# A change to a kernel

A Trainium2 kernel in Tile. Each change is traced through the code before it is run; then its result is given, and at the end why.

## The inputs

From the reference program:

~~~python
D_MODEL = 1024
BATCH = 1
SEQ = 256
DEPTH = 2
GRID_W = 64
CTX_LEN = 256
N_EVEN = (DEPTH + 1) // 2
N_ODD = DEPTH // 2
EPS = 1e-6
POOL_WINDOWS = (2, 4, 8, 16)
POOL_GROUPS = len(POOL_WINDOWS)
POOL_GROUP_DIM = D_MODEL // 16
POOL_DIM = POOL_GROUPS * POOL_GROUP_DIM
HEAD_DIM = 128
N_Q_HEADS = 6
N_KV_HEADS = 2
Q_PER_KV = N_Q_HEADS // N_KV_HEADS
ATTN_DIM = N_Q_HEADS * HEAD_DIM
KV_DIM = N_KV_HEADS * HEAD_DIM
ROPE_THETA = 10000.0
Q_BLOCK = 128
MIX_WIDTH = POOL_DIM + ATTN_DIM
IN_A_WIDTH = POOL_DIM + ATTN_DIM + 2 * KV_DIM
D_INNER = 2 * D_MODEL
SSM_HEAD_DIM = 64
SSM_HEADS = D_INNER // SSM_HEAD_DIM
SSM_GROUPS = 4
HEADS_PER_GROUP = SSM_HEADS // SSM_GROUPS
D_STATE = 128
D_CONV = 4
SSD_CHUNK = 128
CONV_DIM = D_INNER + 2 * SSM_GROUPS * D_STATE
IN_C_WIDTH = D_INNER + CONV_DIM + 2 * SSM_HEADS
D_FF = 2816
FFN_CONV = 3
kernel_name = "hybrid_pool_attn_ssd_convffn_dit"
~~~

The reference program's inputs, by name, type and shape:

~~~text
x: float32 [1, 256, 1024]
c: float32 [1, 1024]
ctx: float32 [1, 256, 1024]
c_ctx: float32 [1024]
ada_w: float32 [2, 1024, 6144]
ada_b: float32 [2, 6144]
norm_w: float32 [2, 4, 1024]
attn_w_in: float32 [1, 1024, 1536]
pool_w: float32 [1, 4, 64, 64]
pool_scale: float32 [1, 256]
q_gain: float32 [1, 128]
k_gain: float32 [1, 128]
attn_w_out: float32 [1, 1024, 1024]
ssm_w_in: float32 [1, 1024, 5184]
ssm_conv_w: float32 [1, 3072, 4]
ssm_conv_b: float32 [1, 3072]
ssm_A_log: float32 [1, 2, 32]
ssm_dt_bias: float32 [1, 2, 32]
ssm_D: float32 [1, 32]
ssm_norm_w: float32 [1, 2048]
ssm_w_out: float32 [1, 2048, 1024]
ffn_w_up: float32 [2, 1024, 5632]
ffn_conv_w: float32 [2, 5632, 3]
ffn_conv_b: float32 [2, 5632]
ffn_w_down: float32 [2, 2816, 1024]
~~~

## The kernel

This version passes the check below. Parts that the changes do not touch are left out, as marked.

~~~python
from contextlib import ExitStack
import numpy as np
import concourse.bass as bass
import concourse.tile as tile
from concourse import mybir
from concourse._compat import with_exitstack
F32 = mybir.dt.float32
F32R = mybir.dt.float32r
AF = mybir.ActivationFunctionType
ALU = mybir.AluOpType
AX = mybir.AxisListType
PSUM = bass.MemoryType.PSUM
DRAM = bass.MemoryType.DRAM
P = 128
D = 1024
KD = 8
SEQ = 256
EPS = 1e-6
HD = 128
FF = 2816
KF = 22
LAT = (0, 1)
CTX = (2, 3)
class Lay:
    def __init__(self):
        self.at = {}
        self.n = 0
    def add(self, name, cols):
        self.at[name] = (self.n, cols)
        self.n += cols
def _layout(items):
    lay = Lay()
    for n, c in items:
        lay.add(n, c)
    return lay
L_ID = _layout([("ident", 128), ("cond", 16), ("nw00", 8), ("nw02", 8), ("nw10", 8), ("nw12", 8)])
L_AT = _layout([("cos", 256), ("sin", 256), ("qg", 128), ("qgs", 128), ("kg", 128), ("kgs", 128),
                ("psc", 2), ("poolw", 256)])
L_FF = _layout([("cw0", 132), ("cb0", 44), ("cw1", 132), ("cb1", 44)])
L_SS = _layout([("tri", 640), ("cw", 96), ("cb", 24), ("D", 16), ("nw", 16), ("dtb", 64), ("alog", 64)])
def host_arrays(inp):
# ... lines 42 to 44 left out
    def fm(v):
        return v.reshape(-1, P).T
    def bc(v):
        return np.broadcast_to(v.reshape(1, -1), (P, v.size))
    def up(w):
        n = w.shape[1] // P
        return np.ascontiguousarray(w.reshape(KD, P, n, P).transpose(2, 1, 0, 3).reshape(n, P, D))
    def mv(w):
        nk, nh = w.shape[0] // P, w.shape[1] // 512
        return np.ascontiguousarray(w.reshape(nk // 2, 2, P, nh, 512).transpose(3, 0, 2, 1, 4).reshape(nh, nk // 2, P, D))
# ... lines 55 to 97 left out
    col = np.tile(np.arange(64, dtype=f), rows)
# ... lines 99 to 124 left out
def tile_backbone(ctx: ExitStack, tc: tile.TileContext, ins, out, dbg=None):
    nc = tc.nc
    V, A, G, T = nc.vector, nc.scalar, nc.gpsimd, nc.tensor
    def in_order(*engines):
        return tc.manual_schedule(engines={e.engine for e in engines})
    keep = tc.keep_in_program_order
    dbg = dbg or {}
    cp = ctx.enter_context(tc.tile_pool(name="cp", bufs=1))
    wp = ctx.enter_context(tc.tile_pool(name="wp", bufs=4))
    hp = ctx.enter_context(tc.tile_pool(name="hp", bufs=1))
    rp = ctx.enter_context(tc.tile_pool(name="rp", bufs=5))
    tp = ctx.enter_context(tc.tile_pool(name="tp", bufs=14))
    sp = ctx.enter_context(tc.tile_pool(name="sp", bufs=4))
    pp = ctx.enter_context(tc.tile_pool(name="pp", bufs=5, space=PSUM))
    pa = ctx.enter_context(tc.tile_pool(name="pa", bufs=2, space=PSUM))
    dp = ctx.enter_context(tc.tile_pool(name="dp", bufs=2, space=DRAM))
    def bank():
        return pp.tile([P, 512], F32, tag="b", name="bank")
    def bank_c():
        return pa.tile([P, 512], F32, tag="c", bufs=1, name="bankc")
    def bank_a():
        return pa.tile([P, 512], F32, tag="a", bufs=2, name="banka")
    class Filler:
        def __init__(self):
            self.q = []
        def add(self, gen):
            self.q.append(gen)
        def step(self, us):
            while us > 0 and self.q:
                try:
                    us -= next(self.q[0])
                except StopIteration:
                    self.q.pop(0)
        def drain(self):
            self.step(1e9)
    fl = Filler()
    def big(shape, dt, name):
        return rp.tile(shape, dt, tag="r16", name=name)
    def tmp(shape, dt=F32, name="tmp"):
        return tp.tile(shape, dt, tag="t2", name=name)
    def tmq(shape, dt=F32):
        return tp.tile(shape, dt, tag="t1", bufs=6, name="tmq")
    pid = cp.tile([P, L_ID.n], F32, tag="pid", name="pid")
    nc.sync.dma_start(out=pid, in_=ins["pid"])
    def pidv(n):
        o, c = L_ID.at[n]
        return pid[:, o:o + c]
    ident = pidv("ident")
    X = []
    for t in range(4):
        X.append(cp.tile([P, D], F32, tag=f"x{t}", name=f"x{t}"))
    def load_x(t):
        nc.sync.dma_start(out=X[t], in_=ins["x" if t < 2 else "ctx"][(t % 2) * P:(t % 2 + 1) * P, :])
    load_x(0)
    load_x(1)
    mh = cp.tile([P, 8], F32, tag="mh", name="mh")
    G.memset(mh, -0.5)
    pff = cp.tile([P, L_FF.n], F32, tag="pff", name="pff")
    def ffv(n):
        o, c = L_FF.at[n]
        return pff[:, o:o + c]
    def wload(src):
        raw = wp.tile([P, D], F32, tag="wr", bufs=4, name="wr")
        nc.sync.dma_start(out=raw, in_=src)
        return raw
    def ada_raw():
        return wp.tile([P, D], F32, tag="wr", bufs=4, name="ar")
    def wsplit(src, dst=None, pin=False):
        raw = wload(src)
        hi = dst[0] if dst else wp.tile([P, D], F32R, tag="wh", bufs=4, name="wh")
        a = A.activation(out=hi, in_=raw, func=AF.Copy)
        if pin:
            keep(a)
        lo = dst[1] if dst else wp.tile([P, D], F32R, tag="wl", bufs=4, name="wl")
        V.tensor_tensor(out=lo, in0=raw, in1=hi.bitcast(F32), op=ALU.subtract)
        return hi, lo
    def mm3(ps, a, b, start, stop, pin=False):
        m = T.matmul(ps, a[0], b[0], start=start, stop=False)
        if pin:
            keep(m)
        T.matmul(ps, a[0], b[1], start=False, stop=False)
        T.matmul(ps, a[1], b[0], start=False, stop=stop)
    sc = cp.tile([P, KD, 2, 16], F32, tag="sc", name="sc")
    c2 = sp.tile([P, 2, KD], F32, tag="c2", bufs=1, name="c2")
    A.activation(out=c2, in_=pidv("cond").rearrange("p (s k) -> p s k", s=2), func=AF.Silu)
    V.tensor_copy(sc, c2.rearrange("p s k -> p k s").unsqueeze(3).to_broadcast([P, KD, 2, 16]))
    def ada_mm(ps, k, raws, o, n, last):
        for j in range(4):
            T.matmul(ps[32 * j:32 * j + 32, o:o + n], sc[:, k].rearrange("p a b -> p (a b)"), raws[j],
                     start=(k == 0), stop=last, skip_group_check=True, tile_position=(0, 32 * j))
    def ada_first(l):
        ps = bank_c()
        for half in range(2):
            more = big([P, 4, D], F32, "adaw")
            for k in range(KD):
                raw = more[:, k // 2] if k % 2 else ada_raw()
                src = ins["ada_w"][k * P:(k + 1) * P, 0:2 * D].rearrange("p (c f) -> p c f", c=2)
                nc.sync.dma_start(out=raw.rearrange("p (c f) -> p c f", c=2), in_=src[:, :, half * 512:half * 512 + 512])
                ada_mm(ps, k, [raw[:, j * 256:(j + 1) * 256] for j in range(4)], half * 256, 256, k == KD - 1)
                if k == KD - 2:
                    bt = tmp([P, 256])
                    nc.sync.dma_start(out=bt, in_=ins["ada_b"][0, :, half * 256:half * 256 + 256])
                yield 0.5
            sb = tmp([P, 256])
            V.tensor_tensor(out=sb, in0=ps[:, half * 256:half * 256 + 256], in1=bt, op=ALU.add)
            pt = (ps if half else bank()).rearrange("p (q c) -> p q c", q=4)
            for q in range(2):
                T.transpose(pt[:, q], sb[:, q * P:(q + 1) * P], ident)
            for s in range(2):
                if half == 0:
                    mod_tile(f"S{l}a{s}")
                    mod_tile(f"G{l}a{s}")
                col = lambda c0: pt[:, 0:2, c0:c0 + 33:32].rearrange("p q u -> p u q")
                kk = lambda t: t[:, 4 * half:4 * half + 4].rearrange("p (u q) -> p u q", u=2)
                V.tensor_copy(kk(mods[f"S{l}a{s}"]), col(16 * s))
                V.scalar_tensor_tensor(out=kk(mods[f"G{l}a{s}"]), in0=col(64 + 16 * s), scalar=1.0, in1=kk(pidv(f"nw{l}0")),
                                       op0=ALU.add, op1=ALU.mult)
            yield 0.0
    def ada_sum(u, w):
        ps = bank_c()
        for k in range(0, KD, 2048 // (4 * w)):
            raws = [ada_raw() for _ in range(2)]
            for h in range(2):
                if w == 512:
                    src = ins["ada_w"][k * P:(k + 1) * P, u * 2048 + h * D:u * 2048 + (h + 1) * D]
                else:
                    src = ins["ada_w"][(k + h) * P:(k + h + 1) * P, u * 2048:u * 2048 + D]
                nc.sync.dma_start(out=raws[h], in_=src)
            if w == 512:
                ada_mm(ps, k, [raws[j // 2][:, (j % 2) * 512:(j % 2) * 512 + 512] for j in range(4)], 0, 512, k == KD - 1)
            else:
                for h in range(2):
                    ada_mm(ps, k + h, [raws[h][:, j * 256:j * 256 + 256] for j in range(4)], 0, 256, k + h == KD - 1)
            if k + 2048 // (4 * w) == KD:
                bt = tmp([P, w])
                nc.sync.dma_start(out=bt, in_=ins["ada_b"][u, :, 0:w])
            yield 0.95
        sb = tmp([P, w])
        V.tensor_tensor(out=sb, in0=ps[:, :w], in1=bt, op=ALU.add)
        yield 0.1
        pt = bank_c().rearrange("p (q c) -> p q c", q=4)
        for q in range(w // P):
            T.transpose(pt[:, q, :], sb[:, q * P:(q + 1) * P], ident)
        return sb, pt
    class Dots:
        ORDER = [(0, 0), (0, 1), (0, 2), (0, 3), (1, 0), (1, 1), (1, 2), (0, 4), (0, 5), (0, 6)]
        def __init__(self, pool):
            self.pool, self.gen, self.owed = pool, self.run(), -1.0
            self.cbs = {s: self.cond(s, hp.tile([P, D], F32, tag=f"gw{s}", bufs=1, name="gw")) for s in range(2)}
            self.pda = cp.tile([P, 80], F32, tag="pda", name="pda")
            nc.sync.dma_start(out=self.pda, in_=ins["pda"])
            self.gc = cp.tile([P, P], F32, tag="gc", name="gc")
            G.memset(self.gc, 0.0)
            self.late = []
        def cond(self, s, cb):
            keep(G.dma_start(out=cb, in_=ins["cc"][s].partition_broadcast(P)))
            return cb
        def wt(self):
            return self.pool.tile([P, D], F32, tag="wt", bufs=3, name="wt")
        def run(self):
            for s, p in self.ORDER:
                if p in (0, 4):
                    cb = self.cond(s, self.wt()) if p else self.cbs[s]
                    keep(A.activation(out=cb, in_=cb, func=AF.Silu))
                shift = {1: f"S1a{s}", 4: "S1f0"}.get(p)
                dst = mod_tile(shift) if shift else sp.tile([P, 8], F32, tag="dots", bufs=4, name="dots")
                for k in range(KD):
                    wt = self.wt()
                    keep(G.dma_start(out=wt, in_=ins["ada_wt"][p * KD + k]))
                    keep(V.tensor_tensor_reduce(out=wt, in0=wt, in1=cb, scale=1.0, scalar=self.pda[:, p * KD + k:p * KD + k + 1],
                                                op0=ALU.mult, op1=ALU.add, accum_out=dst[:, k:k + 1]))
                    if k == 3:
                        self.turn()
                    yield
                if p in (2, 5):
                    n, w = (f"G1a{s}", "nw10") if p == 2 else ("G1f0", "nw12")
                    V.scalar_tensor_tensor(out=mod_tile(n), in0=dst, scalar=1.0, in1=pidv(w), op0=ALU.add, op1=ALU.mult)
                elif not shift:
                    i, o, n = {0: (s, 56, f"0f{s}"), 3: (2, 64, "1a0"), 6: (3, 72, "1f0")}[p]
                    V.tensor_tensor(out=self.gc[:, 32 * i:32 * i + 8], in0=dst, in1=self.pda[:, o:o + 8], op=ALU.mult)
                    self.late.append((i, n))
        def turn(self):
            if not self.late:
                return
            pt = bank_c()[:, :P]
            T.transpose(pt, self.gc, ident)
            for i, n in self.late:
                r = slice(32 * i, 32 * i + 8)
                row = tmq([P, P])
                A.activation(out=row[r], in_=pt[r], func=AF.Copy)
                dt = dp.tile([8, P], F32, tag=f"gd{n}", bufs=1, name="gd")
                G.dma_start(out=dt, in_=row[r])
                gws[n] = dt
            self.late = []
        def step(self, n):
            self.owed += n
            while self.owed >= 1.0:
                self.owed -= 1.0
                next(self.gen, None)
        def drain(self):
            for _ in self.gen:
                pass
            self.turn()
    dots = []
    mods = {}
    def mod_tile(n):
        t = cp.tile([P, 8], F32, tag="m" + n, name="m" + n)
        mods[n] = t
        return t
    gws = {}
    def gate_rows(sb, streams, n):
        nr = tmp([P, 512])
        nc.sync.dma_start(out=nr[0:64], in_=ins["nrow0"])
        gt = tmp([P, 512])
        r = slice(0, 64)
        V.tensor_tensor(out=gt[r], in0=sb[r], in1=nr[r], op=ALU.mult)
        for s in streams:
            dt = dp.tile([2, 512], F32, tag=f"gd{n}{s}", bufs=1, name="gd")
            for j in range(2):
                p0 = 32 * j + 16 * s
                G.dma_start(out=dt[j:j + 1, :], in_=gt[p0:p0 + 1, :])
            gws[f"{n}{s}"] = dt
    def gate_load(n, s, slot):
        w = hp.tile([P, D], F32, tag=f"gw{slot}", bufs=1, name="gw")
        G.dma_start(out=w, in_=gws[f"{n}{s}"].rearrange("a b -> (a b)").partition_broadcast(P))
        gws[f"{n}{s}"] = w
    def unit(u):
        if u == 0:
            yield from ada_first(0)
            return
        sb, pt = yield from ada_sum(u, 512 if u == 1 else 256)
        for s in range(2):
            if u == 1:
                c0 = 64 + 16 * s
                V.tensor_copy(mod_tile(f"S0f{s}").rearrange("p (j q) -> p j q", j=2),
                              pt[:, :, c0:c0 + 33:32].rearrange("p q j -> p j q"))
            else:
                V.scalar_tensor_tensor(out=mod_tile(f"G0f{s}").rearrange("p (j q) -> p j q", j=4),
                                       in0=pt[:, 0:2, 16 * s:16 * s + 97:32].rearrange("p q j -> p j q"), scalar=1.0,
                                       in1=pidv("nw02").rearrange("p (j q) -> p j q", j=4), op0=ALU.add, op1=ALU.mult)
        if u == 1:
            gate_rows(sb, range(2), "0a")
    def rsqrt(ss):
        n = ss.shape[1]
        r = sp.tile([P, n], F32, tag="rs", bufs=8, name="rs")
        G.tensor_tensor(out=r, in0=ss, in1=mh[:, :n], op=ALU.pow)
        return r
    BF16 = mybir.dt.bfloat16
    side = []
    def aside(n=1):
        for _ in range(n):
            if side:
                next(side[0], None)
    def normed(x):
        s2 = sp.tile([P, 2], F32, tag="ss2", bufs=8, name="ss2")
        xn = [tmp([P, 512]) for _ in range(2)]
        A.activation(out=xn[0], in_=x[:, 0:512], func=AF.Square, scale=1.0 / 32.0, accum_out=s2[:, 0:1])
        V.tensor_tensor_reduce(out=xn[1], in0=x[:, 512:1024], in1=x[:, 512:1024], scale=1.0 / D, scalar=EPS, op0=ALU.mult,
                               op1=ALU.add, accum_out=s2[:, 1:2])
        ss = sp.tile([P, 1], F32, tag="ss", bufs=8, name="ss")
        V.tensor_tensor(out=ss, in0=s2[:, 0:1], in1=s2[:, 1:2], op=ALU.add)
        r = rsqrt(ss)
        aside(2)
        for i in range(2):
            V.tensor_scalar(out=xn[i], in0=x[:, i * 512:(i + 1) * 512], scalar1=r, scalar2=None, op0=ALU.mult)
        return xn
    def make_h(tiles, h, gain, shift, base, stage=None, fill=(0.0, 0.0), stops=(), full=None):
        n = len(tiles) * P
        q = 512 // n
        xn = [normed(X[t]) for t in tiles]
        fl.step(fill[0])
        pss = [bank().rearrange("p (k t) -> p k t", k=q) for _ in range(KD // q)]
        for i, x in enumerate(xn):
            for k in range(KD):
                T.transpose(pss[k // q][:, k % q, i * P:(i + 1) * P], x[k // 4][:, (k % 4) * P:(k % 4 + 1) * P], ident)
            if i == 0:
                fl.step(fill[1])
        src = [pss[k // q][:, k % q] for k in range(KD)]
        if stage is not None:
            for kk in range(4):
                A.activation(out=stage[:, 2 * kk:2 * kk + 2, base:base + 256], in_=pss[kk], func=AF.Copy)
# ... lines 406 to 420 left out
    def run(*gens):
        for gen in gens:
            for _ in gen:
                pass
    def act_tiles(n):
        return big([P, KD, 512], F32R, n + "h"), big([P, KD, 512], F32R, n + "l")
    class Resid:
        def __init__(self, t, gate, pre=None):
            self.t, self.pre, self.gate = t, pre, gate
            self.gw = gws[gate + ("0" if t < 2 else "1")]
            self.s2 = sp.tile([P, 2], F32, tag="rss2", bufs=8, name="rss2")
            self.ys = {}
        def half(self, i, ps):
# ... lines 434 to 442 left out
            self.ys[i] = y
            if not last:
                return
            ss = sp.tile([P, 1], F32, tag="ss", bufs=8, name="ss")
# ... lines 447 to 455 left out
    def down(name, act, nk, groups, gate, pre=None, lead=2, room=None, tick=None, end=None, pre_acts=0):
        src = ins[name]
        tiles = [t for g in groups for t in g]
        res = {}
        nkp = nk // 2
        class Acts:
            def __init__(self, g):
                self.c0, self.n, self.a = g[0] * P, len(g) * P, {}
            def __call__(self, k):
                q = 4 if self.n == P else 1
                k0 = k - k % q
                if k0 not in self.a:
                    self.a[k0] = act(k0, min(q, nk - k0), self.c0, self.n)
                return [a[:, k - k0] for a in self.a[k0]]
        def prod(pss, w, k, g, ak, pin=False):
            wk = [a[:, (k % 2) * 512:(k % 2) * 512 + 512] for a in w]
            for i, t in enumerate(g):
                mm3(pss[t], [a[:, i * P:(i + 1) * P] for a in ak], wk, k == 0, k == nk - 1, pin)
        ws = {}
        def ahead(i):
            if i not in ws and i < 2 * nkp:
                ws[i] = wsplit(src[i // nkp, i % nkp], spare.pop(0) if i >= nkp + 4 and spare else None, pin=i >= nkp)
        both = Acts(tiles)
        spare = []
# ... lines 480 to 492 left out
        def second():
            def halves():
                for t in tiles:
                    res[t] = Resid(t, gate, pre(t) if pre else None)
                    res[t].half(0, first.pss[t])
# ... lines 498 to 501 left out
            def part(gi, kp):
                g = groups[gi]
                for k in (2 * kp, 2 * kp + 1):
                    prod(pss, ws[nkp + kp], k, g, acts[gi](k), tick is not None)
                    yield 0.65 * len(g)
            def rest():
                for kp in range(nkp - lead, nkp):
                    yield from part(1, kp)
            ahead(nkp)
            for step in range(nkp):
                ahead(nkp + step + 1)
                if tick:
                    tick()
                if step == 1:
                    halves()
                    pss.update({t: bank() for t in groups[1]})
                run(part(0, step))
                if step >= lead:
                    run(part(1, step - lead))
            if end:
                end()
# ... lines 523 to 534 left out
    def attention():
        with ExitStack() as es:
            ap_ = es.enter_context(tc.tile_pool(name="at", bufs=1))
            pat = ap_.tile([P, L_AT.n], F32, tag="pat", name="pat")
            def pv(n):
                o, c = L_AT.at[n]
                return pat[:, o:o + c]
# ... lines 542 to 565 left out
            for n in ("k", "q"):
                rc = ap_.tile([P, 2, P], F32, tag=n + "rc", name=n + "rc")
                rs = ap_.tile([P, 2, P], F32, tag=n + "rs", name=n + "rs")
# ... lines 569 to 576 left out
            vs = ap_.tile([P, 4, 256], F32, tag="vs", name="vs")
            def heads(ps, t, nh, kind, dst, h0):
# ... lines 579 to 581 left out
                ss = sp.tile([P, 4], F32, tag="ss4", bufs=4, name="ss4")
# ... lines 583 to 601 left out
                else:
                    V.tensor_tensor(out=ro[:, :nh], in0=qn[:, :nh],
                                    in1=pv(kind + "g").unsqueeze(1).to_broadcast([P, nh, P]), op=ALU.mult)
                def turn():
                    pt = bank().rearrange("p (h t) -> p h t", h=4)
                    for i in range(nh):
                        T.transpose(pt[:, i], ro[:, i], ident)
                    o = slice(t * P, (t + 1) * P)
                    A.activation(out=dst[0][:, h0:h0 + nh, o], in_=pt[:, :nh], func=AF.Copy)
                    V.tensor_tensor(out=dst[1][:, h0:h0 + nh, o], in0=pt[:, :nh],
                                    in1=dst[0][:, h0:h0 + nh, o].bitcast(F32), op=ALU.subtract)
                return turn
            def chunk(c):
                ws = ws0 if c == 0 else wnext + [wsplit(ins["w_in"][1, kp]) for kp in range(1, 4)]
                return lambda k, a, b: [w[:, (k % 2) * 512 + a:(k % 2) * 512 + b] for w in ws[k // 2]]
            def col(a, t):
                return [x[:, t * P:(t + 1) * P] for x in a]
            turn = None
            wnext = []
            ada1, ada2 = unit(1), unit(2)
            def ada_step(a):
                next(a, None)
            for c in range(2):
# ... lines 625 to 629 left out
                for t in range(4):
                    ps = pss[t] if pss else (bank_a, bank)[t % 2]()
                    for k in range(4 if pss else 0, KD):
                        mm3(ps, [a[:, k, t * P:(t + 1) * P] for a in h], wk(k, 0, 512), k == 0, k == KD - 1)
                    if turn:
                        turn()
                    if (c, t) == (0, 2):
                        wnext.append(wsplit(ins["w_in"][1, 0]))
                    ada_step(ada1)
                    if c == 0:
                        A.activation(out=vs[:, t], in_=ps[:, 256:512], func=AF.Copy)
                        turn = heads(ps, t, 2, "k", kT, 0)
                    else:
                        turn = heads(ps, t, 4, "q", qT, 0)
            mixes = []
            padded, pooled = [], []
            def last_chunk(turn):
                ws2 = [wsplit(ins["w_in"][2, kp]) for kp in range(4)]
                wk = lambda k, a, b: [w[:, (k % 2) * 512 + a:(k % 2) * 512 + b] for w in ws2[k // 2]]
                for m in range(2):
                    ps = (bank, bank_a)[m]()
                    for k in range(KD):
                        mm3(ps, wk(k, m * P, m * P + P), [a[:, k, :] for a in h], k == 0, k == KD - 1)
                        if m == 0 and k == 1:
                            turn()
                        yield 0.65
                    u = tmp([P, 2, 280])
                    A.activation(out=u[:, :, 16:272], in_=ps.rearrange("p (s t) -> p s t", s=2), func=AF.Copy)
                    padded.append(u)
                turn = None
                for t in range(4):
                    ps = (bank, bank_a)[t % 2]()
                    for k in range(KD):
                        mm3(ps[:, :256], [a[:, k, t * P:(t + 1) * P] for a in h], wk(k, 256, 512), k == 0, k == KD - 1)
                        if turn and k == 3:
                            turn()
                            turn = None
                        yield 0.33
                    turn = heads(ps, t, 2, "q", qT, 4)
                turn()
            def pool_window(m):
                u = padded[m]
# ... lines 672 to 691 left out
            def pool_out(m):
                ps = bank()
                T.matmul(ps, pv("poolw").rearrange("p (m o) -> p m o", m=2)[:, m], pooled[m].rearrange("p s t -> p (s t)"),
                         start=True, stop=True)
                o, _ = L_AT.at["psc"]
                pf = tmp([P, 512])
                V.tensor_scalar(out=pf, in0=ps, scalar1=pat[:, o + m:o + m + 1], scalar2=None, op0=ALU.mult)
                hi, lo = mixes[m][:, 0, 3], mixes[m][:, 1, 3]
                A.activation(out=hi, in_=pf, func=AF.Copy)
                V.tensor_tensor(out=lo, in0=pf, in1=hi.bitcast(F32), op=ALU.subtract)
            scale = HD ** -0.5
            class Att:
                def __init__(self, t, g):
                    self.t, self.g = t, g
                    self.keys = slice(0, 512) if t < 2 else slice(256, 512)
                    self.nkt = 4 if t < 2 else 2
                def scores(self):
                    t, g, nk = self.t, self.g, self.nkt * P
                    self.pe = []
                    for i in range(3):
# ... lines 712 to 714 left out
                        mx = sp.tile([P, 1], F32, tag="mx", bufs=8, name="mx")
# ... lines 716 to 718 left out
                        sm = sp.tile([P, 1], F32, tag="sm", bufs=8, name="sm")
# ... lines 720 to 722 left out
                        self.pe.append(e)
                def turn(self):
                    self.pts = []
                    for kt in range(self.nkt):
                        pt = bank()
                        for i in range(3):
                            T.transpose(pt[:, i * P:(i + 1) * P], self.pe[i][:, kt * P:(kt + 1) * P], ident)
                        sb = tmp([P, 384])
                        if kt % 2 == 0:
                            V.tensor_copy(sb, pt[:, :384])
                        else:
                            A.activation(out=sb, in_=pt[:, :384], func=AF.Copy)
                        self.pts.append(sb)
                def values(self):
                    t, g = self.t, self.g
                    kt0 = 0 if t < 2 else 2
                    po = bank()
                    for kt in range(self.nkt):
                        T.matmul(po[:, :384], vs[:, kt0 + kt, g * P:(g + 1) * P], self.pts[kt], start=(kt == 0),
                                 stop=(kt == self.nkt - 1))
                    pov = po[:, :384].rearrange("p (h t) -> p h t", h=3)
                    d0, d1 = (mixes[g][:, i, 0:3, t * P:(t + 1) * P] for i in range(2))
                    A.activation(out=d0, in_=pov, func=AF.Copy)
                    V.tensor_tensor(out=d1, in0=pov, in1=d0.bitcast(F32), op=ALU.subtract)
            order = [(2, 0, 0), (3, 0, 1), (4, 0, 2), (5, 1, 0), (6, 1, 1), (7, 1, 2), (0, 0, 3), (1, 1, 3)]
            res = {}
            def out_split(half):
                return [wsplit(ins["w_out"][half, kp]) for kp in range(4)]
            def out_prod(half, ws, t, bk):
                ps = bk()
                for n, (k, m, i) in enumerate(order):
                    mm3(ps, [mixes[m][:, j, i, t * P:(t + 1) * P] for j in range(2)],
                        [w[:, (k % 2) * 512:(k % 2) * 512 + 512] for w in ws[k // 2]], n == 0, n == 7)
                    yield 0.65
                if t not in res:
                    res[t] = Resid(t, "0a")
                res[t].half(half, ps)
            atts = [Att(0, 0), Att(1, 0), Att(0, 1), Att(1, 1), Att(2, 0), Att(3, 0), Att(2, 1), Att(3, 1)]
            mixes.append(big([P, 2, 4, 512], F32R, "mix0"))
            fl.drain()
            fl.add(last_chunk(turn))
            fl.step(1.3)
            atts[0].scores()
            fl.step(2.6)
            ada_step(ada1)
            atts[1].scores()
            fl.step(2.6)
            ada_step(ada1)
            atts[0].turn()
            fl.step(4.2)
            ada_step(ada1)
            atts[0].values()
            fl.step(4.2)
            ada_step(ada1)
            atts[1].turn()
            fl.step(4.2)
            ada_step(ada1)
            atts[1].values()
# ... lines 781 to 788 left out
            for i in range(2, 8):
                ada_step(ada2)
                if i == 2:
                    ws = out_split(0)
                fl.step(1.8)
                if i < 7:
                    atts[i + 1].scores()
                ada_step(ada2)
                fl.step(1.8)
                atts[i].turn()
                fl.step(1.8)
                atts[i].values()
                if i == 2:
# ... lines 802 to 812 left out
            fl.add(out_prod(1, ws1, 3, bank_a))
            fl.step(1.0)
            ws = out_split(0)
            fl.add(out_prod(0, ws, 2, bank_a))
# ... lines 817 to 820 left out
    def dump_fm(n, a):
        for i in range(2):
            for k in range(KD):
                nc.sync.dma_start(out=dbg[n][i, k * P:(k + 1) * P, :], in_=a[i][:, k, :].bitcast(F32))
    def dump_x(n, tiles):
        if n in dbg:
            for t in tiles:
                nc.sync.dma_start(out=dbg[n][t * P:(t + 1) * P, :], in_=X[t])
    raws1 = []
    def ffn(l, prev, nt):
        N = nt * P
        ns = nt // 2
        h = None
        cw = ffv(f"cw{l}").rearrange("p (m j) -> p m j", j=3)
        cb = ffv(f"cb{l}")
        def prod(ps, w, o, n):
            for k in range(KD):
                mm3(ps[:, o:o + n], [a[:, k * P:(k + 1) * P] for a in w], [a[:, k, o:o + n] for a in h], k == 0, k == KD - 1)
                yield 0.65 * n / 512
        early = [0, KF, 1, KF + 1]
        ews, eps, hs = [], [], []
        def lat_first():
            for m, bk in zip(early, (bank_a, bank_a, bank, bank)):
                ews.append(wsplit(ins[f"w_up{l}"][m]))
                eps.append(bk())
                yield from prod(eps[-1], ews[-1], 0, 256)
        full, rows = [], {}
        def counted(t, gen):
            rows[t] = 0
            for _ in gen:
                rows[t] += 1
                yield
        def tile_first(t):
            if t == 0:
                eps.extend([bank_a(), bank_a(), bank_c(), bank()])
            for k in range(KD):
                yield 0.9
                while rows[t] < k + 2 and next(hs[t], True) is None:
                    pass
                for w, ps in zip(range(4), eps):
                    T.matmul(ps[:, t * P:(t + 1) * P], raws1[0][:, w, k * P:(k + 1) * P], full[t][k // 4][:, k % 4],
                             start=(k == 0), stop=(k == KD - 1), skip_group_check=True)
        for g in prev:
            if h is None and nt == 4:
                h = act_tiles("f")
            elif h is None:
                b = big([P, 2, KD, 256], F32R, "f")
                h = b[:, 0], b[:, 1]
            if g == LAT:
                run(make_h(LAT, h, f"G{l}f0", f"S{l}f0", 0, fill=(6.0, 1.0)))
            elif g == CTX:
                fl.add(lat_first())
                run(make_h(CTX, h, f"G{l}f1", f"S{l}f1", 256, fill=(6.0, 1.0)))
                fl.drain()
            else:
                full.append([tmp([P, 4, P]) for _ in range(2)])
                if g == (1,):
                    fl.add(tile_first(0))
                hs.append(counted(g[0], make_h(g, h, f"G{l}f0", f"S{l}f0", g[0] * P, fill=(6.9 if g == (0,) else 100.0, 0.0),
                                               stops=range(1, KD), full=full[-1])))
                next(hs[-1])
                if g == (0,):
                    side.append(hs[0])
                    aside(2)
                else:
                    side.clear()
                    run(tile_first(1), hs[1])
        per = 4096 // N
        gts = [big([P, per, N], F32, f"g{i}") for i in range((KF + per - 1) // per)]
        gT = lambda m: gts[m // per][:, m % per]
        def conv(ps, m):
            u = tmp([P, 512])
            A.activation(out=u[:, :N], in_=ps[:, :N], func=AF.Identity, scale=cw[:, m, 1:2], bias=cb[:, m:m + 1])
            u3 = u[:, :N].rearrange("p (s t) -> p s t", s=ns)
            p3 = ps[:, :N].rearrange("p (s t) -> p s t", s=ns)
            V.scalar_tensor_tensor(out=u3[:, :, 1:256], in0=p3[:, :, 0:255], scalar=cw[:, m, 0:1],
                                   in1=u3[:, :, 1:256], op0=ALU.mult, op1=ALU.add)
            V.scalar_tensor_tensor(out=u3[:, :, 0:255], in0=p3[:, :, 1:256], scalar=cw[:, m, 2:3],
                                   in1=u3[:, :, 0:255], op0=ALU.mult, op1=ALU.add)
            return u
        def glu(m, val, gate):
            A.activation(out=gate[:, :N], in_=gate[:, :N], func=AF.Silu)
            V.tensor_tensor(out=gT(m), in0=val[:, :N], in1=gate[:, :N], op=ALU.mult)
        us = []
        for i, (m, ps) in enumerate(zip(early, eps)):
            if ns == 2:
                run(prod(ps, ews[i], 256, 256))
            us.append(conv(ps, m))
        glu(0, us[0], us[1])
        glu(1, us[2], us[3])
        first = 2
        if ns == 2:
            es = ExitStack()
            dots.append(Dots(es.enter_context(tc.tile_pool(name="ar", bufs=3))))
        def gsplit(k, m, c0, n):
            g = gts[k // per][:, k % per:k % per + m, c0:c0 + n]
            mk = tmp if m * n > 256 else tmq
            hi, lo = tmp([P, m, n], F32R), mk([P, m, n], F32R)
            A.activation(out=hi, in_=g, func=AF.Copy)
            V.tensor_tensor(out=lo, in0=g, in1=hi.bitcast(F32), op=ALU.subtract)
            return hi, lo
        def room():
            xw = [big([P, 4, D], F32R, "xw") for _ in range(2)]
            return [(xw[i // 2][:, 2 * (i % 2)], xw[i // 2][:, 2 * (i % 2) + 1]) for i in range(4)]
        def end():
            dots[0].drain()
            es.close()
        down_first, down_second = down(f"w_dn{l}", gsplit, KF, [LAT, CTX] if ns == 2 else [(0,), (1,)], f"{l}f",
                                       **(dict(tick=lambda: dots[0].step(0.8), end=end, lead=5, room=room, pre_acts=4) if ns == 2 else {}))
        for m in range(first, KF):
            us = []
            if m == KF - 1:
                down_first.split(2 + l)
            for mm in (m, m + KF):
                w = wsplit(ins[f"w_up{l}"][mm])
                ps = bank()
                run(prod(ps, w, 0, N))
                us.append(conv(ps, mm))
                if ns == 2:
                    dots[0].step(1.43)
            glu(m, *us)
        fl.drain()
        if ns == 2:
            gate_load("0f", 0, 0)
            gate_load("0f", 1, 1)
        for _ in down_first():
            if ns == 2:
                dots[0].step(0.4)
        yield from down_second()
    def ssm(prev):
        with ExitStack() as es:
            g = next(prev)
            ap_ = es.enter_context(tc.tile_pool(name="ss", bufs=1))
            pss = ap_.tile([P, L_SS.n], F32, tag="pss", name="pss")
            nc.sync.dma_start(out=pss, in_=ins["pss"])
            def pv(n):
                o, c = L_SS.at[n]
                return pss[:, o:o + c]
            tri = pv("tri").rearrange("p (i c) -> p i c", i=5)
            le, ge, gt_, lt, ones = (tri[:, i] for i in range(5))
            cw = pv("cw").rearrange("p (m j) -> p m j", j=4)
            cb_ = pv("cb")
            hh = act_tiles("h1")
            def proj(ps, m, N, w=None, nxt=None):
                w = w or wsplit(ins["w_sin"][m])
                for k in range(KD):
                    if nxt and k in nxt:
                        nxt[k]()
                    mm3(ps[:, :N], [a[:, k * P:(k + 1) * P] for a in w], [a[:, k, :N] for a in hh], k == 0, k == KD - 1)
                    yield 0.65 * N / 512
            def conv(*a):
                for f in conv_steps(*a):
                    f()
            def conv_steps(ps, ch, ns, u, cw=cw, cb_=cb_):
                N = 256 * ns
                A.activation(out=u, in_=ps[:, :N], func=AF.Identity, scale=cw[:, ch, 2:3], bias=cb_[:, ch:ch + 1])
                u3 = u.rearrange("p (s t) -> p s t", s=ns)
                p3 = ps[:, :N].rearrange("p (s t) -> p s t", s=ns)
                def tap(j, sh):
                    if sh > 0:
                        a, b = u3[:, :, sh:256], p3[:, :, 0:256 - sh]
                    else:
                        a, b = u3[:, :, 0:256 + sh], p3[:, :, -sh:256]
                    V.scalar_tensor_tensor(out=a, in0=b, scalar=cw[:, ch, j:j + 1], in1=a, op0=ALU.mult, op1=ALU.add)
                def last():
                    if cw is not cwh:
                        A.activation(out=u, in_=u, func=AF.Silu)
                        return
                    th = tmp([P, 512])
                    A.activation(out=th[:, :N], in_=u, func=AF.Tanh)
                    A.activation(out=th[:, :N], in_=th[:, :N], func=AF.Copy, bias=1.0)
                    G.tensor_tensor(out=u, in0=u, in1=th[:, :N], op=ALU.mult)
                return [lambda: tap(1, 1), lambda: tap(0, 2), lambda: tap(3, -1), last]
            cwh = ap_.tile([P, 120], F32, tag="cwh", name="cwh")
            o, _ = L_SS.at["cw"]
            G.tensor_scalar(out=cwh, in0=pss[:, o:o + 120], scalar1=0.5, scalar2=None, op0=ALU.mult)
            cwh, cbh = cwh[:, 0:96].rearrange("p (m j) -> p m j", j=4), cwh[:, 96:120]
            bct = []
            state = {}
            zearly = {}
            def z_tile(j, t2=False, w=None, nxt=None):
                zp = (bank_a if t2 and j != 1 else bank)()
                yield from proj(zp, 10 + 2 * j, 256, w, nxt)
                zs = (tmp if t2 else tmq)([P, 256])
                A.activation(out=zs, in_=zp[:, :256], func=AF.Tanh, scale=0.5)
                V.scalar_tensor_tensor(out=zs, in0=zs, scalar=1.0, in1=zp[:, :256], op0=ALU.add, op1=ALU.mult)
                zearly[j] = zs
            def c_first():
                for j in range(3):
                    yield from z_tile(j, True, wsplit(ins["w_sin"][10 + 2 * j]))
                for g in range(4):
                    ps = (bank_a, bank)[g % 2]()
                    yield from proj(ps, 5 + g, 256, wsplit(ins["w_sin"][5 + g]))
                    conv(ps, 20 + g, 1, bct[1][:, g])
            run(make_h(LAT, hh, "G1a0", "S1a0", 0, fill=(6.0, 1.0)))
            for g in prev:
                if g == CTX:
                    b = big([P, 4096], F32, "bct")
                    bct += [b[:, 0:2048].rearrange("p (g t) -> p g t", g=4), b[:, 2048:3072].rearrange("p (g t) -> p g t", g=4),
                            b[:, 3072:4096].rearrange("p (g t n) -> p g t n", g=4, t=2)]
                    fl.add(c_first())
                    run(make_h(CTX, hh, "G1a1", "S1a1", 256, fill=(6.0, 1.0)))
                    fl.drain()
            BT, CT, Bk = bct
            def projd(m, N):
                ps = (bank, bank_a)[m % 2]()
                run(proj(ps, m, N))
                return ps
            ps = projd(0, 512)
            dts = tmp([P, 512])
            A.activation(out=dts, in_=ps, func=AF.Copy)
            pt = bank().rearrange("p (t c) -> p t c", t=4)
            for t in range(4):
                T.transpose(pt[:, t], dts[:, t * P:(t + 1) * P], ident)
            def t64(name):
                return ap_.tile([P, 4, 64], F32, tag=name, name=name)
            xr, e, den, z2, pz = (tmq([P, 4, 64]) for _ in range(5))
            V.tensor_tensor(out=xr, in0=pt[:, :, 0:64], in1=pv("dtb").unsqueeze(1).to_broadcast([P, 4, 64]), op=ALU.add)
            A.activation(out=e, in_=xr, func=AF.Abs)
            A.activation(out=e, in_=e, func=AF.Exp, scale=-1.0)
            V.tensor_scalar(out=den, in0=e, scalar1=2.0, scalar2=None, op0=ALU.add)
            V.reciprocal(out=den, in_=den)
            V.tensor_tensor(out=e, in0=e, in1=den, op=ALU.mult)
            V.tensor_tensor(out=z2, in0=e, in1=e, op=ALU.mult)
            V.tensor_scalar(out=pz, in0=z2, scalar1=1.0 / 17.0, scalar2=None, op0=ALU.mult)
            for n in (15, 13, 11, 9, 7, 5, 3):
                V.scalar_tensor_tensor(out=pz, in0=pz, scalar=1.0 / n, in1=z2, op0=ALU.add, op1=ALU.mult)
            V.scalar_tensor_tensor(out=pz, in0=pz, scalar=1.0, in1=e, op0=ALU.add, op1=ALU.mult)
            V.tensor_scalar(out=xr, in0=xr, scalar1=0.0, scalar2=None, op0=ALU.max)
            dt = t64("dt")
            V.scalar_tensor_tensor(out=dt, in0=pz, scalar=2.0, in1=xr, op0=ALU.mult, op1=ALU.add)
            na = tmp([P, 64])
            A.activation(out=na, in_=pv("alog"), func=AF.Exp)
            av = t64("av")
            V.scalar_tensor_tensor(out=av, in0=dt, scalar=-1.0, in1=na.unsqueeze(1).to_broadcast([P, 4, 64]),
                                   op0=ALU.mult, op1=ALU.mult)
            lnd = tmq([P, 2, 64])
            V.tensor_scalar(out=lnd, in0=dt[:, 0:2], scalar1=1e-37, scalar2=None, op0=ALU.max)
            A.activation(out=lnd, in_=lnd, func=AF.Ln)
# ... lines 1060 to 1070 left out
            ex = ap_.tile([P, 448], F32, tag="ex", name="ex")
            A.activation(out=ex, in_=cs[:, :448], func=AF.Exp)
            EX = ex[:, 0:128].rearrange("p (i h) -> p i h", h=32)
            WS = ex[:, 128:384].rearrange("p (d t h) -> p t d h", d=2, t=4)
            ET = ex[:, 384:448].rearrange("p (d h) -> p d h", d=2)
            VX = ap_.tile([P, 2, 64], F32, tag="VX", name="VX").rearrange("p t (d h) -> p t d h", d=2)
            dt4 = dt.rearrange("p t (d h) -> p t d h", d=2)
            V.tensor_tensor(out=VX, in0=dt4[:, 2:4], in1=WS[:, 2:4], op=ALU.mult)
            XC = ap_.tile([P, 2, 32], F32, tag="XC", name="XC")
# ... lines 1080 to 1083 left out
            LW = ap_.tile([72, 4, P], F32R, tag="LW", name="LW")
# ... lines 1085 to 1098 left out
            def head_rows(hi, lo, src, scale):
                nh = tmp([64, 4, P], F32R)
                A.activation(out=hi, in_=src[0:32], func=AF.Copy, scale=scale)
                A.activation(out=nh[32:64], in_=src[32:64], func=AF.Copy, scale=scale)
                V.scalar_tensor_tensor(out=lo, in0=src[32:64], scalar=scale, in1=nh[32:64].bitcast(F32), op0=ALU.mult,
                                       op1=ALU.subtract)
# ... lines 1105 to 1111 left out
            def b_conv(g):
                conv(projd(1 + g, 512), 16 + g, 2, BT[:, g])
            def b_turn(g):
                pt = bank()
                for t in range(2):
                    T.transpose(pt[:, t * P:(t + 1) * P], BT[:, g, 256 + t * P:256 + (t + 1) * P], ident)
                A.activation(out=Bk[:, g], in_=pt[:, :256].rearrange("p (t n) -> p t n", t=2), func=AF.Copy)
# ... lines 1119 to 1121 left out
            acc = ap_.tile([P, 256], F32, tag="acc", name="acc")
            G.memset(acc, 0.0)
            def gsplit(k, m, c0, n):
                g = gt[:, k:k + m, c0:c0 + n]
                mk = tmp if m * n > 256 else tmq
                hi, lo = tmp([P, m, n], F32R), mk([P, m, n], F32R)
                A.activation(out=hi, in_=g, func=AF.Copy)
                V.tensor_tensor(out=lo, in0=g, in1=hi.bitcast(F32), op=ALU.subtract)
                return hi, lo
            wsp = {}
            def ahead(m):
                return lambda: wsp.__setitem__(m, wsplit(ins["w_sin"][m]))
            def inputs(j):
                x, z = 9 + 2 * j, 10 + 2 * j
                more = j not in zearly
                nx = {2: ahead(x + 2)} if j < 15 else {}
                ps = bank_a()
                yield from proj(ps, x, 512, wsp.pop(x, None), {4: ahead(z)} if more else nx)
                xs = tmp([P, 512])
                cs = conv_steps(ps, j, 2, xs, cwh, cbh)
                state[j] = xs
                if more:
                    yield from z_tile(j, False, wsp.pop(z), {**nx, **dict(zip((0, 1, 2, 5), cs))})
                else:
                    for f in cs:
                        f()
            def stream():
                for j in range(1, 16):
                    yield from inputs(j)
            cbs = {}
            def group_products(g):
                pc = bank().rearrange("p (c l) -> p c l", c=2)
                for c in range(2):
                    T.matmul(pc[:, c], BT[:, g, c * P:(c + 1) * P], CT[:, g], start=True, stop=True)
                CB = tmp([P, 2, 256])
                A.activation(out=CB, in_=pc, func=AF.Copy)
                CM = [tmp([P, 2, 2, P]) for _ in range(2)]
                for c in range(2):
                    G.tensor_tensor(out=CM[c], in0=CB[:, c, c * P:(c + 1) * P].unsqueeze(1).unsqueeze(1).to_broadcast([P, 2, 2, P]),
                                    in1=tri[:, 0:2].unsqueeze(2).to_broadcast([P, 2, 2, P]), op=ALU.mult)
                cbs[g] = CB, CM
            decays = {}
            def decay_exp(j):
                for c in range(2):
                    pm = bank().rearrange("p (d h l) -> p d h l", d=2, h=2)
                    for d in range(2):
                        T.matmul(pm[:, d], LW[:, 2 * d + c], hr[:, 2 * j:2 * j + 2], start=(d == 0), stop=(d == 1),
                                 skip_group_check=True)
                    M = tmp([P, 2, 2, P])
                    V.tensor_scalar(out=M, in0=pm, scalar1=88.0, scalar2=None, op0=ALU.min)
                    A.activation(out=M, in_=M, func=AF.Exp)
                    decays[j, c] = M
            def decay_sum(j):
                Ms = []
                CM = cbs[j // 4][1]
                for c in range(2):
                    M = decays.pop((j, c))
                    V.tensor_tensor(out=M, in0=M, in1=CM[c], op=ALU.mult)
                    G.tensor_tensor(out=M[:, 0], in0=M[:, 0], in1=M[:, 1], op=ALU.add)
                    Ms.append(M[:, 0])
                decays[j] = Ms
# ... lines 1183 to 1190 left out
            def finish(j):
                xs, yc = done.pop(j)
                for c in range(2):
                    T.matmul(py[0][:, c * P:(c + 1) * P], yc[:, c], ident, start=False, stop=True, skip_group_check=True)
# ... lines 1195 to 1206 left out
            def room():
                aw = big([P, 4, D], F32, "uw")
                for i, m in enumerate((0, KF, 1, KF + 1)):
                    nc.sync.dma_start(out=aw[:, i], in_=ins["w_up1"][m])
                raws1.append(aw)
                xw = [big([P, 4, D], F32R, "xw") for _ in range(2)]
                return [(xw[i // 2][:, 2 * (i % 2)], xw[i // 2][:, 2 * (i % 2) + 1]) for i in range(4)]
# ... lines 1214 to 1216 left out
            for j in range(16):
                g = j // 4
                hs = slice(2 * j, 2 * j + 2)
                xs = state.pop(j)
                CB = cbs[g][0]
                pt = bank().rearrange("p (t h q) -> p t h q", t=4, h=2)
                for t in range(4):
                    T.transpose(pt[:, t].rearrange("p h q -> p (h q)"), xs[:, t * P:(t + 1) * P], ident)
                XD = tmp([P, 2, 2, 2, 64])
# ... lines 1226 to 1228 left out
                XL = tmq([P, 2, 2, 64])
                A.activation(out=XL, in_=pt[:, 0:2], func=AF.Copy)
                XW = tmq([P, 2, 2, 64])
                for d in range(2):
                    V.tensor_tensor(out=XW[:, d], in0=pt[:, d], in1=XC[:, d, hs].unsqueeze(2).to_broadcast([P, 2, 64]),
                                    op=ALU.mult)
                fl.step(2.6)
                if j:
                    finish(j - 1)
# ... lines 1238 to 1249 left out
                if j < 15:
                    decay_exp(j + 1)
                fl.step(2.6 if j else 3.9)
                pi = bank().rearrange("p (i c) -> p i c", i=4)
                for d in range(2):
                    for c in range(2):
                        far = c != d
                        T.matmul(pi[:, 2 * d + c], CT[:, g, c * P:(c + 1) * P], hc[:, 1 if far else 0, d], start=True,
                                 stop=not far)
                        if far:
                            T.matmul(pi[:, 2 * d + c], CB[:, d, c * P:(c + 1) * P],
# ... lines 1261 to 1267 left out
                py[0] = bank_c()
                Ms = decays.pop(j)
                for c in range(2):
                    o = slice(c * P, (c + 1) * P)
# ... lines 1272 to 1276 left out
                if j < 15:
                    while j + 1 not in zearly or j + 1 not in state:
                        fl.step(0.1)
                    fl.step(1.3)
            fl.step(2.0)
            finish(15)
            fl.step(5.0)
            pr = bank()
            for t in LAT:
                T.matmul(pr[:, 2 * t:2 * t + 2], acc[:, t * P:(t + 1) * P], ones[:, 0:2], start=True, stop=True)
            ss = sp.tile([P, 2], F32, tag="ss2", bufs=8, name="ss2")
# ... lines 1288 to 1290 left out
            r32 = sp.tile([P, 2], F32, tag="rs", bufs=8, name="rs")
# ... lines 1292 to 1302 left out
def kernel(**inputs):
    import concourse.bacc as bacc
    from concourse.bass_utils import run_bass_kernel_spmd
    arrays = host_arrays(inputs)
    nc = bacc.Bacc("TRN2", target_bir_lowering=False, num_devices=1)
    aps = {n: nc.dram_tensor("in_" + n, a.shape, mybir.dt.from_np(a.dtype), kind="ExternalInput").ap()
           for n, a in arrays.items()}
    o = nc.dram_tensor("out", (SEQ, D), F32, kind="ExternalOutput").ap()
    with tile.TileContext(nc) as tc:
        tile_backbone(tc, aps, o)
    r = run_bass_kernel_spmd(nc, [{"in_" + n: a for n, a in arrays.items()}], core_ids=[0])
    return r.results[0]["out"].reshape(1, SEQ, D)
~~~

## The check

Each version is built for the chip and then run in the instruction-level simulator with its race detector on. The run must end, and the outputs must be finite and agree with the reference within bounds. A version can fail by a data race, a semaphore race, a deadlock, NaN or inf, wrong values, a read of memory that it has not written, or a refusal by the build. The simulator fills memory that was never written with NaN and refuses most reads of bytes that still belong to an earlier tile. Tile gives a tile its slot at its first write; tiles of one tag take their slots in the order in which the code first writes them, while other ready work may be reordered; a deadlock over slots is found when the kernel is built.

## Change 1, to the kernel above

~~~diff
--- before.py
+++ after.py
@@ -284,7 +284,7 @@
         def run(self):
             for s, p in self.ORDER:
                 if p in (0, 4):
-                    cb = self.cond(s, self.wt()) if p else self.cbs[s]
+                    cb = self.cond(s, self.wt()) if p else self.cbs.pop(s)
                     keep(A.activation(out=cb, in_=cb, func=AF.Silu))
                 shift = {1: f"S1a{s}", 4: "S1f0"}.get(p)
                 dst = mod_tile(shift) if shift else sp.tile([P, 8], F32, tag="dots", bufs=4, name="dots")
@@ -937,7 +937,7 @@
                 run(prod(ps, w, 0, N))
                 us.append(conv(ps, mm))
                 if ns == 2:
-                    dots[0].step(1.43)
+                    dots[0].step(1.35)
             glu(m, *us)
         fl.drain()
         if ns == 2:
~~~

### Trace

1. Hunks in order.
 - Hunk 1, `Dots.run`: `self.cbs[s]` becomes `self.cbs.pop(s)`. It touches the dict holding the two `hp` tiles with tags `gw0` and `gw1` (bufs=1, [128,1024] F32).
 - Hunk 2, `ffn`: `dots[0].step(1.43)` becomes `step(1.35)`. It changes how many `Dots` items are issued inside the `for m in range(first, KF)` loop. Tags affected through timing include `wt` (bufs=3), `dots`, `gw0`, `gw1` and bank `c`.

2. Can the pop raise a KeyError? `ORDER` holds p=0 twice, as (0,0) and (1,0), so key 0 and key 1 are each popped once. For p=4, `self.cond(s, self.wt()) if p` takes the other arm. No printed line reads `cbs` afterwards except the `group_products` dict of the same name, which is a separate local. Closed by `if p else`.

3. Does the pop lose the tile early? The local `cb` carries the object through p=0..3 for s=0 and p=0..2 for s=1. A release depends on a tile's accessors, and the accessors are unchanged. Same tile, same `A.activation(out=cb, in_=cb, func=AF.Silu)`, same reads `in1=cb`. Hunk 1 is inert.

4. Count the items before the change. `owed` starts at -1.0. The loop covers m=2..21, 20 trips with two `mm` each, so 40 calls. 40 × 1.43 = 57.2, less 1.0 is 56.2, so 56 calls of `next`. Each `next` issues one k item. 56 = 7 × 8, which is exactly the entries (0,0),(0,1),(0,2),(0,3),(1,0),(1,1),(1,2). The last item is k=7 of (1,2), the final reader of the `gw1` tile.

5. Count after the change. First trip: owed 0.35, no item; second call 1.70, one item. At the middle, 20 calls give 27.0 - 1.0 = 26 items, or one fewer by float rounding. At the end 54.0 - 1.0 = 53, perhaps 52. 53 = 48 + 5: entry (1,2) has issued k=0..4, and k=5,6,7 remain.

6. What follows the loop? `fl.drain()`, then `gate_load("0f", 0, 0)` and `gate_load("0f", 1, 1)`. Is `gws["0f1"]` a DRAM tile by then? (1,0) puts it in `late` when resumed at item 41, and `turn()` runs at k==3 of (1,1), item 44. 44 is below 52, so it is. `gws["0f0"]` comes at item 12. No missing key and no unwritten read here.

7. Is slot `gw0` free? The last reader of `cbs[0]` is (0,3) k=7, item 32, already issued. The first `gate_load` closes.

8. Is slot `gw1` free? `w = hp.tile([P, D], F32, tag=f"gw{slot}", bufs=1, name="gw")` followed by `G.dma_start(out=w, ...)` needs the only `gw1` slot. The old tile still has three readers ahead: `tensor_tensor_reduce(... in1=cb ...)` for k=5,6,7. Those are issued later, from `dots[0].step(0.4)` in the `down_first()` loop. So the gate DMA must wait for reads that stand after it in the code.

9. Do those reads depend on the gate DMA? Each needs `keep(G.dma_start(out=wt, ...))`, on the same GpSimd queue as the gate DMA, and pinned with `keep_in_program_order`. If the pin holds that DMA behind the earlier `G.dma_start(out=w)`, the cycle is: gate DMA waits for release of old `gw1`; release waits for the reduce at k=5; that waits for its `wt` DMA; that stands behind the gate DMA.

10. Could reordering break the cycle? The gate DMA is not itself pinned, and other ready work may move ahead of a write lacking its slot. If `keep` only orders pinned instructions among themselves, the three `wt` DMAs overtake it and the slot is freed. The printed lines do not define `keep` further. The Trainium skill does not say how this pin treats unpinned neighbours.

11. Would the outcome otherwise be a race or stale data? The slot is not handed over until the old readers are done, so overwriting `cb` early is excluded. The values of the dot products do not depend on pacing, and `end()` drains the remaining items. The `wt` slots rotate from a free pool with at most one long-held `cb` from p=4, so two remain.

12. Other neighbours: `down_first` bodies are partly left out, and so are the reads of `gw` in `Resid.half`; on the printed lines `halves()` runs at step 1 of `second`, after the `down_first` loop.

13. Weighing: the pop is harmless. The slower pace puts the `gw1` refill before three reads of the tile it replaces, where the earlier pace reached exactly item 56. The forecast is a slot deadlock found at build, with a pass remaining if the scheduler may move the pinned loads past the blocked gate load.

Verdict before the run: it deadlocks (chance of passing: 33 in 100).

### Result

The version deadlocked.

~~~text
DeadlockException: Deadlock detected!
Tile gw_5938 (needed by I-5939, InstDMACopy from kernel.py::349) is waiting for a slot of tag 'gw0' of pool 'hp' (bufs=1); all of that tag's slots are held by gw_4096.
Tile gw_4098 (needed by I-4099, InstDMACopy from kernel.py::349) is waiting for a slot of tag 'gw1' of pool 'hp' (bufs=1); all of that tag's slots are held by gw_2451.
Tile wh_5315 (needed by I-5316, InstActivation from kernel.py::195) is waiting for a slot of tag 'wh' (without tag= or offset=, a tile's tag is its name) of pool 'wp' (bufs=4); all of that tag's slots are held by wh_4807, wh_4856, wh_4905, wh_5281.
Tile wr_5506 (needed by I-5507, InstDMACopy from kernel.py::188) is waiting for a slot of tag 'wr' (without tag= or offset=, a tile's tag is its name) of pool 'wp' (bufs=4); all of that tag's slots are held by wr_5313, wr_5347, wr_5434, wr_5470.
If the tiles on a line above must be live at the same time, raise bufs= for their tag or give some of them another tag.
  line 1311, in kernel: with tile.TileContext(nc) as tc:
~~~

## Trying a fix

Step 8 found it: gw_4098, the `gate_load("0f", 1, 1)` tile, wants tag 'gw1', held by gw_2451, whose reads k=5, 6, 7 of (1,2) stand later. The 1.35 pace is at fault; three more items must precede the gate loads.

~~~diff
--- before.py
+++ after.py
@@ -942,4 +942,5 @@
         fl.drain()
         if ns == 2:
+            dots[0].step(3.2)
             gate_load("0f", 0, 0)
             gate_load("0f", 1, 1)
~~~

The 40 calls add 54.0, and 3.2 more makes 57.2, so after the initial -1.0 exactly 56 items stand before the gate loads, with 0.2 owed as at the old pace; rounding cannot change that count. The last reader of the old gw1 tile is then ahead of its refill. Three wt loads now bunch after the last glu, but each slot frees by reads already issued. The remaining risk is a different order around the left-out split lines, judged small. Chance of passing: 92 in 100.

The patched version passed the check.

The run confirms that 56 items ahead of the gate loads remove the deadlock, with both hunks of the change left in; it was a run of the check, not on a chip. The patch cures the fault. It gives up spreading the last items: three, or four in step 5's rounding case, are issued together after the up-projection loop.

## Why change 1 failed

The deciding rule comes from the message and the code: a tag with one slot cannot be refilled while its holder's readers are ordered after the refill. The message does not print the link that orders them so; it is likely that the kept `wt` loads, on the same GpSimd queue, stay behind the gate load. Before the change only the pace protected these lines: 57.2 - 1.0 = 56.2 gave 56 items, ending exactly with k=7 of (1,2).

On a chip. The build stops while the instructions are being ordered, so no program exists and nothing reaches a chip.

The trace in hindsight. The forecast was right. Steps 5 and 8 decided it, with the count of 53 or 52 and the readers left behind the refill. Step 9's cycle through the `wt` loads was put conditionally, and step 10 left open whether pinned loads might overtake the unpinned gate load; the deadlock settles that nothing freed the slot, though the message does not name the link itself. The finding of steps 2 and 3 that the pop is inert agrees with the patched version, which keeps the pop and passes. Step 12 rested partly on left-out lines of `down` and `Resid`, without bearing on the outcome.

To carry over. When a pacing constant of interleaved work changes, recount the items issued before each first write of a new tile that must take an old tile's slot; with one slot, that is every new tile of the tag. Check that the last reader of the old tile comes before that write in code order, or that nothing holds the reader behind the write.
